# A change to a kernel

A Trainium2 kernel in Tile. Each change is traced through the code before it is run; then its result is given, and at the end why.

## The inputs

From the reference program:

~~~python
D_MODEL = 1024
BATCH = 1
SEQ = 512
DEPTH = 2
GRID_W = 64
CTX_LEN = 256
HEAD_DIM = 64
BRANCH_WIDTH = D_MODEL // 2
FOURIER_GROUP_DIM = 64
FOURIER_GROUPS = BRANCH_WIDTH // FOURIER_GROUP_DIM
CONV_WIDTH = BRANCH_WIDTH
CONV_KERNEL = 31
GQA_Q_HEADS = BRANCH_WIDTH // HEAD_DIM
GQA_GROUP = 4
GQA_KV_HEADS = GQA_Q_HEADS // GQA_GROUP
DIFF_QK_DIM = HEAD_DIM
DIFF_V_DIM = 2 * HEAD_DIM
DIFF_HEADS = BRANCH_WIDTH // DIFF_V_DIM
N_BRANCH = 4
FFN_HIDDEN = -(-8 * D_MODEL // (3 * 256)) * 256
ROPE_BASE = 10000.0
AXIS_ROT_DIM = HEAD_DIM // 2
Q_BLOCK = 128
EPS = 1e-6
LN_EPS = 1e-5
_IN_SIZES = (BRANCH_WIDTH,
             2 * CONV_WIDTH,
             GQA_Q_HEADS * HEAD_DIM,
             GQA_KV_HEADS * HEAD_DIM,
             GQA_KV_HEADS * HEAD_DIM,
             DIFF_HEADS * 2 * DIFF_QK_DIM,
             DIFF_HEADS * 2 * DIFF_QK_DIM,
             DIFF_HEADS * DIFF_V_DIM,
             N_BRANCH * D_MODEL)
IN_COLS = sum(_IN_SIZES)
~~~

The reference program's inputs, by name, type and shape:

~~~text
x: float32 [1, 512, 1024]
c: float32 [1, 1024]
ctx: float32 [1, 256, 1024]
c_ctx: float32 [1024]
w_ada: float32 [2, 1024, 6144]
b_ada: float32 [2, 6144]
norm_mix: float32 [2, 1024]
w_in: float32 [2, 1024, 7936]
w_four: float32 [2, 512, 1024]
conv_w: float32 [2, 31, 512]
conv_b: float32 [2, 512]
conv_ln_g: float32 [2, 512]
conv_ln_b: float32 [2, 512]
w_conv: float32 [2, 512, 1024]
q_norm: float32 [2, 64]
k_norm: float32 [2, 64]
w_gqa: float32 [2, 512, 1024]
lam_q1: float32 [2, 64]
lam_k1: float32 [2, 64]
lam_q2: float32 [2, 64]
lam_k2: float32 [2, 64]
diff_norm: float32 [2, 128]
w_diff: float32 [2, 512, 1024]
w_out: float32 [2, 1024, 1024]
norm_ffn: float32 [2, 1024]
w_ffn1: float32 [2, 1024, 2816]
w_ffn3: float32 [2, 1024, 2816]
w_ffn2: float32 [2, 2816, 1024]
final_norm: float32 [1024]
~~~

## The kernel

This version passes the check below. Parts that the changes do not touch are left out, as marked.

~~~python
import math
from contextlib import ExitStack
import numpy as np
import concourse.bass as bass
import concourse.tile as tile
from concourse import mybir
from concourse.masks import make_identity
from concourse._compat import with_exitstack
F32 = mybir.dt.float32
F32R = mybir.dt.float32r
AF = mybir.ActivationFunctionType
ALU = mybir.AluOpType
AX = mybir.AxisListType
PSUM = bass.MemoryType.PSUM
DRAM = bass.MemoryType.DRAM
P = 128
D = 1024
NC_ = D // P
X = 512
CT = 256
NTOK = X + CT
DEPTH = 2
FF = 2816
NF = FF // P
KT = 31
# ... lines 26 to 29 left out
CO = X + KT - 1
OFF_F, OFF_C, OFF_GQ, OFF_GK, OFF_GV, OFF_DQ, OFF_DK, OFF_DV, OFF_G = (
    0, 512, 1536, 2048, 2176, 2304, 2816, 3328, 3840)
def segs(lo, hi):
    out = []
    if lo < X:
        out.append((lo, min(hi, X), 0))
    if hi > X:
        out.append((max(lo, X), hi, 1))
    return out
@with_exitstack
def block_kernel(ctx: ExitStack, tc: tile.TileContext, x, c, ctx_in, c_ctx, w_ada, b_ada, norm_mix, w_in,
# ... lines 42 to 45 left out
    cp = ctx.enter_context(tc.tile_pool(name="cp", bufs=1))
    hp = ctx.enter_context(tc.tile_pool(name="hp", bufs=1))
    accp = ctx.enter_context(tc.tile_pool(name="accp", bufs=8))
    wp = ctx.enter_context(tc.tile_pool(name="wp", bufs=4))
    tp = ctx.enter_context(tc.tile_pool(name="tp", bufs=3))
    smp = ctx.enter_context(tc.tile_pool(name="smp", bufs=6))
    dp = ctx.enter_context(tc.tile_pool(name="dp", bufs=1, space=DRAM))
    def ttile(n=512, name="t"):
        t = tp.tile([P, 512], F32, tag="t", name=name)
        return t[:, :n]
# ... lines 56 to 67 left out
    cosT = cp.tile([P, X], F32, name="cosT")
    sinT = cp.tile([P, X], F32, name="sinT")
    cols = cp.tile([P, 4, P], F32, name="cols")
    sil = cp.tile([P, NC_, 32], F32, name="sil")
    neglam = cp.tile([P, DEPTH], F32, name="neglam")
    xd = dp.tile([NC_, P, NTOK], F32, name="xd")
    C_BADA, C_NM, C_NF = 0, 96, 112
    mods = {}
# ... lines 76 to 83 stand in the diff
                c0 = b * 2048 + j * 512
                nc.sync.dma_start(w, w_ada[l, k * P:(k + 1) * P, c0:c0 + 512])
                nc.tensor.matmul(pa[32 * j:32 * j + 32, :512], lhsT=sil[:, k, :], rhs=w,
                                 start=(k == 0), stop=(k == NC_ - 1), tile_position=(0, 32 * j))
# ... lines 88 to 94 stand in the diff
            mods[l] = cp.tile([P, 48, 2], F32, tag=f"mod{l}", name=f"mod{l}")
        m = mods[l]
        src = pt[:, :512].rearrange("p (q j r) -> p j q r", q=4, j=4, r=32)[:, :, :, 0:2]
        nc.vector.tensor_copy(m[:, b * 16:(b + 1) * 16, :].rearrange("p (j q) r -> p j q r", j=4), src)
        for r in range(2):
            nc.vector.tensor_add(m[:, b * 16:(b + 1) * 16, r], m[:, b * 16:(b + 1) * 16, r],
                                 cols[:, 0, C_BADA + 48 * l + 16 * b:C_BADA + 48 * l + 16 * (b + 1)])
        def fold(o, cn):
            for r in range(2):
                nc.vector.tensor_scalar(m[:, o:o + 8, r], m[:, o:o + 8, r], 1.0, None, op0=ALU.add)
                nc.vector.tensor_mul(m[:, o:o + 8, r], m[:, o:o + 8, r], cols[:, 0, cn + 8 * l:cn + 8 * l + 8])
        if b == 0:
            fold(8, C_NM)
        if b == 1:
            nc.vector.tensor_scalar(m[:, 16:24, :], m[:, 16:24, :], 0.5, None, op0=ALU.mult)
        if b == 2:
            fold(32, C_NF)
        yield
    xT = []
    with ExitStack() as st:
        ip = st.enter_context(tc.tile_pool(name="ip", bufs=1, reuse_waits="tile"))
        ps = st.enter_context(tc.tile_pool(name="ips", bufs=8, space=PSUM, reuse_waits="tile"))
        rows = [ip.tile([P, P], F32, name=f"rows{g}") for g in range(4)]
# ... lines 118 to 134 left out
        xrow = ip.tile([P, 6, D], F32, name="xrow")
        nc.scalar.dma_start(xrow[:, 0:4], x.rearrange("o (t p) d -> p (o t) d", p=P))
        nc.scalar.dma_start(xrow[:, 4:6], ctx_in.rearrange("o (t p) d -> p (o t) d", p=P))
        for g in (3, 0, 1, 2):
            pc = ps.tile([P, 512], F32, tag="T", name="pc")
# ... lines 140 to 142 left out
        th = smp.tile([P, 16], F32, tag="sil", name="th")
        nc.scalar.activation(th, cols[:, 3, 24:40], AF.Tanh, scale=0.5)
        nc.vector.tensor_scalar(th, th, 0.5, 0.5, op0=ALU.mult, op1=ALU.add)
        for r in range(2):
            nc.vector.tensor_mul(sil[:, :, r], th[:, 8 * r:8 * r + 8], cols[:, 3, 24 + 8 * r:32 + 8 * r])
        nc.vector.tensor_scalar(cols[:, 1:3, 0:4 * KT], cols[:, 1:3, 0:4 * KT], 0.5, None, op0=ALU.mult)
        nc.vector.tensor_scalar(cols[:, 3, 8:24], cols[:, 3, 8:24], 0.5, None, op0=ALU.mult)
        for l in range(DEPTH):
            li = 0.8 - 0.6 * math.exp(-0.3 * l)
            nc.vector.tensor_scalar(col(3, 40 + l), col(3, 40 + l), 1.0 - li, None, op0=ALU.mult)
        for cch in range(NC_):
            xc = accp.tile([P, NTOK], F32, tag="acc", name="xT")
            for lo, hi in ((0, 384), (384, 768)):
                pt = ps.tile([P, 512], F32, tag="T", name="ptx")
                for t in range(lo // P, hi // P):
# ... lines 158 to 164 stand in the diff
        lamv = ip.tile([P, 4, DEPTH, 64], F32, name="lamv")
        for i, v in enumerate((lam_q1, lam_k1, lam_q2, lam_k2)):
            nc.scalar.dma_start(lamv[:, i], v.unsqueeze(0).to_broadcast([P, DEPTH, 64]))
        lq = ip.tile([P, 2, DEPTH, 64], F32, name="lq")
        ls = ip.tile([P, 2, DEPTH], F32, name="ls")
        for i in range(2):
            nc.vector.tensor_mul(lq[:, i], lamv[:, 2 * i], lamv[:, 2 * i + 1])
        nc.vector.reduce_sum(ls, lq, axis=AX.X)
        nc.scalar.activation(ls, ls, AF.Exp)
        nc.vector.tensor_sub(neglam, ls[:, 1], ls[:, 0])
        for l in range(DEPTH):
            li = 0.8 - 0.6 * math.exp(-0.3 * l)
            nc.vector.tensor_scalar(neglam[:, l:l + 1], neglam[:, l:l + 1], -li, None, op0=ALU.add)
    def rstd(stat, n, scale, eps, name="r"):
        v = smp.tile([P, 16], F32, tag="var", name="var")
        nc.vector.tensor_scalar(v[:, :n], stat, scale, eps, op0=ALU.mult, op1=ALU.add)
# ... lines 181 to 187 stand in the diff
            if k == 0:
                nc.scalar.activation(acc, xs[k][:, lo:hi], AF.Square)
            else:
# ... lines 191 to 201 stand in the diff
            hn = ttile(hi - lo, "hn")
            nc.vector.tensor_mul(hn, xs[k][:, lo:hi], pb[:, :hi - lo])
            for a, b, rr in segs(lo, hi):
                nc.vector.tensor_scalar(hn[:, a - lo:b - lo], hn[:, a - lo:b - lo], mod[:, oA + k, rr:rr + 1],
                                        mod[:, oB + k, rr:rr + 1], op0=ALU.mult, op1=ALU.add)
            nc.scalar.copy(h[:, 0, k, lo:hi], hn)
            nc.vector.tensor_sub(h[:, 1, k, lo:hi], hn, h[:, 0, k, lo:hi])
    def wsplit(st, n):
        wh = wp.tile([P, 4, P], F32R, tag="wh", name="wh")
        nc.scalar.copy(wh[:, :n], st[:, :n])
        wl = wp.tile([P, 4, P], F32R, tag="wl", name="wl")
        nc.vector.tensor_sub(wl[:, :n], st[:, :n], wh[:, :n])
        return [(wh[:, i], wl[:, i]) for i in range(n)]
    def wload(W, r0, c0, nk):
        res = []
        for kb in range(0, nk, 4):
            n = min(4, nk - kb)
            s = wp.tile([P, 4, P], F32, tag="ws", name="ws", bufs=3)
            nc.sync.dma_start(s[:, :n], W[r0 + kb * P:r0 + (kb + n) * P, c0:c0 + P].rearrange("(c p) n -> p c n", p=P))
            res += wsplit(s, n)
        return res
    def wload_pair(W, j):
        res = []
        for kb in range(0, NC_, 4):
            s = wp.tile([P, 4, P], F32, tag="ws", name="ws", bufs=3)
            for a in range(2):
                c0 = OFF_GQ + 64 * (j + 4 * a)
                nc.sync.dma_start(s[:, :, 64 * a:64 * a + 64],
                                  W[kb * P:(kb + 4) * P, c0:c0 + 64].rearrange("(c p) n -> p c n", p=P))
            res += wsplit(s, 4)
        return res
    def wload_gqa(W, c0):
        s = wp.tile([P, 4, P], F32, tag="ws", name="ws", bufs=3)
        for a in range(2):
            nc.sync.dma_start(s[64 * a:64 * a + 64],
                              W[256 * a:256 * a + 256, c0:c0 + P].rearrange("(c p) n -> p c n", p=64))
# ... lines 238 to 245 left out
    for l in range(DEPTH):
        last = l == DEPTH - 1
        NT = X if last else NTOK
        nqt = NT // P
        halves = [(0, X)] if last else [(0, 384), (384, 768)]
        kvh = [(0, 384), (384, 768)]
        mod = mods[l]
        cw = 1 + l
        with ExitStack() as st:
            sp = st.enter_context(tc.tile_pool(name="sp", bufs=10 if last else 9, reuse_waits="tile"))
            pp = st.enter_context(tc.tile_pool(name="pp", bufs=1, space=PSUM, reuse_waits="tile"))
            def stile(shape, dt=F32, name="s"):
                n = 1
                for d in shape:
                    n *= d
                t = sp.tile([P, 2 * NTOK], dt, tag="s", name=name)
                v = t[:, :n]
                if len(shape) == 2:
                    v = v.rearrange("p (a b) -> p a b", a=shape[0])
                if len(shape) == 3:
                    v = v.rearrange("p (a b c) -> p a b c", a=shape[0], b=shape[1])
                return v
            def etile(n=NTOK, name="e"):
                t = sp.tile([P, NTOK], F32, tag="e", name=name, bufs=3)
                return t[:, :n]
# ... lines 271 to 282 stand in the diff
                return (lambda k: h[:, 0, k, lo:hi]), (lambda k: h[:, 1, k, lo:hi])
            def gt_tile(n):
                t = sp.tile([P, halves[0][1]], F32, tag="g", name="tg", bufs=2)
                return t[:, :n]
            def unit(ws, lo, hi):
# ... lines 288 to 290 left out
            r52 = [(0, X)] if last else [(0, X), (X, NTOK)]
            NU = X + KT - 1 if last else UB
            NA = X if last else AB
            def utile(n, name):
                return sp.tile([P, NU], F32, tag="u", name=name, bufs=5)[:, :n]
            ubw = [(0, 15), (15 + X, 15 + X + 15)]
            if not last:
                ubw = [(0, 15), (15 + X, CO + 15), (CO + 15 + CT, UB)]
            ub, ca = [], []
            for cch in range(4):
# ... lines 301 to 305 left out
                for lo, hi in r52:
                    pg = unit(wg, lo, hi)
                    tg = ttile(hi - lo, "tg")
                    nc.scalar.activation(tg, pg, AF.Tanh, scale=0.5)
                    pa = unit(wa, lo, hi)
                    uo = 15 + lo if lo < X else CO + 15 + lo - X
                    nc.vector.scalar_tensor_tensor(u[:, uo:uo + hi - lo], tg, 1.0, pa, op0=ALU.add, op1=ALU.mult)
                ub.append(u)
            def conv_taps():
                for cch in range(4):
                    a = utile(NA, "ca")
                    for t in range(KT):
                        u = ub[cch][:, t:t + NA]
                        w = cols[:, cw, 4 * t + cch:4 * t + cch + 1]
                        if t == 0:
                            nc.vector.tensor_scalar(a, u, w, col(3, 4 * l + cch), op0=ALU.mult, op1=ALU.add)
                        else:
                            nc.vector.scalar_tensor_tensor(a, u, w, a, op0=ALU.mult, op1=ALU.add)
                    ca.append(a)
            NR = 384 if not last else 256
            zs = stile([4, NR], name="zs")
            zd = stile([4, NR], name="zd")
            zm = smp.tile([P, 4, 2], F32, tag="zm", name="zm", bufs=1)
            dft = [stile([2, X], name="dft") for _ in range(2)]
# ... lines 330 to 373 left out
            for cch in range(4):
# ... lines 375 to 381 left out
                if not last:
                    po = bank()
                    for kt in range(4, 6):
                        nc.tensor.matmul(po[:, :CT], lhsT=us[kt // 3][:, kt % 3, cch * P:(cch + 1) * P],
                                         rhs=dftb[:, 1 + kt - 4], start=(kt == 4), stop=(kt == 5))
                    nc.scalar.copy(y[:, 0, X:], po[:, :CT])
                    nc.vector.tensor_sub(y[:, 1, X:], po[:, :CT], y[:, 0, X:])
                yhl.append(y)
            macc = []
            def gate_units(b, yh):
                res = []
                for n in range(NC_):
                    box = {}
                    for hi_, (lo, hi) in enumerate(halves):
                        def f(n=n, lo=lo, hi=hi, hi_=hi_, box=box):
                            if hi_ == 0:
# ... lines 398 to 402 left out
                                if b == 0:
                                    macc.append(accp.tile([P, NTOK], F32, tag="acc", name="macc"))
                            pg = unit(box["g"], lo, hi)
                            tg = gt_tile(hi - lo)
                            nc.scalar.activation(tg, pg, AF.Tanh, scale=0.5)
# ... lines 408 to 410 left out
                            if b == 0:
                                nc.vector.scalar_tensor_tensor(m, tg, 1.0, py, op0=ALU.add, op1=ALU.mult)
                            else:
                                nc.vector.scalar_tensor_tensor(tg, tg, 1.0, py, op0=ALU.add, op1=ALU.mult)
                                nc.vector.tensor_add(m, m, tg)
                        res.append(f)
                return res
            four_units = gate_units(0, yhl)
            def rot_rope(src, o):
                rot = ttile(X, "rot")
                for bl in range(4):
                    nc.gpsimd.dma_start(rot[bl * 32:bl * 32 + 32], src[(bl ^ 1) * 32:(bl ^ 1) * 32 + 32, :X])
                nc.vector.tensor_mul(rot, rot, sinT)
                nc.vector.tensor_mul(src[:, :X], src[:, :X], cosT)
                nc.vector.tensor_add(o[:, :X], src[:, :X], rot)
            def split(src, n, name):
                y = stile([2, NTOK], F32R, name)
                nc.scalar.copy(y[:, 0, :n], src[:, :n])
                nc.vector.tensor_sub(y[:, 1, :n], src[:, :n], y[:, 0, :n])
                return y
            def qk_gqa(ws, hs, gcol, isq):
                n = hs[-1][1]
                e = sp.tile([P, NT], F32, tag="qe", name="qe", bufs=1) if isq else etile(name="ke")
                pst = bank()
                for lo, hi in hs:
                    pu = unit(ws, lo, hi)
                    sq = ttile(hi - lo, "sq")
                    nc.scalar.activation(sq, pu, AF.Square)
                    nc.scalar.activation(e[:, lo:hi], pu, AF.Copy, scale=gcol)
                    for t in range(lo // P, hi // P):
                        nc.tensor.matmul(pst[:, 2 * t:2 * t + 2], lhsT=sq[:, t * P - lo:(t + 1) * P - lo], rhs=half2,
# ... lines 442 to 444 left out
                r = rstd(pst[:, :2 * nt], 2 * nt, 1.0 / 64, EPS)
                if isq:
                    rq = smp.tile([P, 12], F32, tag="rq", name="rq", bufs=2)
                    nc.vector.tensor_scalar(rq[:, :2 * nt], r[:, :2 * nt], 0.125, None, op0=ALU.mult)
                    return e, rq
                for lo, hi in hs:
                    pr = bank()
                    for t in range(lo // P, hi // P):
                        for a in range(2):
                            nc.tensor.matmul(pr[64 * a:64 * a + 64, t * P - lo:(t + 1) * P - lo],
                                             lhsT=r[:, 2 * t + a:2 * t + a + 1].to_broadcast([P, 64]), rhs=ident,
                                             start=True, stop=True)
                    nc.vector.tensor_mul(e[:, lo:hi], e[:, lo:hi], pr[:, :hi - lo])
                return split(e, n, "khl")
            def v_tok(ws, store):
                e = etile(name="vf")
                for lo, hi in kvh:
                    nc.scalar.copy(e[:, lo:hi], unit(ws, lo, hi))
                for a, b in ((0, 4), (4, 6)):
                    pv = bank()
# ... lines 465 to 485 stand in the diff
                    b = min(nkt, a + 4)
                    pb = bank()
                    for t in range(a, b):
                        nc.tensor.transpose(pb[:, (t - a) * P:(t - a + 1) * P], e[:, t * P:(t + 1) * P], ident)
                    src = pb[:, :(b - a) * P].rearrange("p (t q) -> p t q", q=P)
                    nc.scalar.copy(pt[:, 0, a:b], src)
                    nc.vector.tensor_sub(pt[:, 1, a:b], src, pt[:, 0, a:b])
                return pt
            def krange(t):
                return (0, NTOK) if t < 4 else (X, CT)
            yc = []
            def conv_ln():
                chs = ca
                accs = [etile(name="cs")]
                rr = [(0, X, 0)] if last else [(0, X, 0), (X, NTOK, CO)]
                s = accs[0]
                for a, b, o in rr:
                    nc.vector.tensor_add(s[:, a:b], chs[0][:, o:o + b - a], chs[1][:, o:o + b - a])
                    for i in (2, 3):
                        nc.vector.tensor_add(s[:, a:b], s[:, a:b], chs[i][:, o:o + b - a])
                vs = etile(name="vs")
                for a, b, o in rr:
                    pm = bank()
                    nc.tensor.matmul(pm[:, :b - a], lhsT=mean1.to_broadcast([P, P]), rhs=s[:, a:b], start=True, stop=True)
                    for i in range(4):
                        nc.vector.tensor_sub(chs[i][:, o:o + b - a], chs[i][:, o:o + b - a], pm[:, :b - a])
                        if i == 0:
                            nc.scalar.activation(vs[:, a:b], chs[i][:, o:o + b - a], AF.Square)
                        else:
                            q = ttile(b - a, "csq")
                            nc.scalar.activation(q, chs[i][:, o:o + b - a], AF.Square)
                            nc.vector.tensor_add(vs[:, a:b], vs[:, a:b], q)
                    pst = bank()
                    nt = (b - a) // P
                    for t in range(nt):
                        nc.tensor.matmul(pst[:, t:t + 1], lhsT=vs[:, a + t * P:a + (t + 1) * P], rhs=ones2[:, 0:1],
                                         start=True, stop=True)
                    r = rstd(pst[:, :nt], nt, 1.0 / 512, LN_EPS)
                    pr = bank()
                    for t in range(nt):
                        nc.tensor.transpose(pr[:, t * P:(t + 1) * P], r[:, t:t + 1].to_broadcast([P, P]), ident)
                    for i in range(4):
# ... lines 528 to 540 stand in the diff
            kg = qk_gqa(wload(w_in[l], 0, OFF_GK, NC_), kvh, col(3, 44 + l), False)
            vg = stile([6, 2, P], F32R, "vg")
            def store_vg(pv, a, b):
                src = pv.rearrange("p (t g d) -> p t g d", g=2, d=64)
                nc.scalar.copy(vg[:, a:b, :, 0:64], src)
                nc.vector.tensor_sub(vg[:, a:b, :, 64:128], src, vg[:, a:b, :, 0:64])
            v_tok(wload(w_in[l], 0, OFF_GV, NC_), store_vg)
            def ytile(name):
                return sp.tile([P, NT], F32, tag="y", name=name, bufs=4)
            def proj_q(j):
                return qk_gqa(wload_pair(w_in[l], j), halves, col(3, 42 + l), True)
            class Filler:
                def __init__(self, units, steps):
                    self.u, self.n, self.steps, self.i, self.d = units, len(units), steps, 0, 0
                def step(self):
                    self.i += 1
                    want = self.n * self.i // self.steps
                    while self.d < want:
                        self.u[self.d]()
# ... lines 560 to 601 stand in the diff
            def qk_diff(c0, hs):
                n = hs[-1][1]
                ws = wload(w_in[l], 0, c0, NC_)
                e = etile(name="qkd")
                for lo, hi in hs:
                    nc.scalar.copy(e[:, lo:hi], unit(ws, lo, hi))
                rot_rope(e, e)
                return split(e, n, "qkd")
            for hd in range(4):
                k = qk_diff(OFF_DK + hd * P, kvh)
                q = qk_diff(OFF_DQ + hd * P, halves)
                v = stile([2, 6, P], F32R, "vd")
                def store_vd(pv, a, b, v=v):
                    src = pv.rearrange("p (t d) -> p t d", d=P)
                    nc.scalar.copy(v[:, 0, a:b], src)
                    nc.vector.tensor_sub(v[:, 1, a:b], src, v[:, 0, a:b])
                v_tok(wload(w_in[l], 0, OFF_DV + hd * P, NC_), store_vd)
                o = ytile("yd")
# ... lines 620 to 634 stand in the diff
                    pt = transp(es[0], nk // P)
                    if t % 4 == 0:
# ... lines 637 to 644 stand in the diff
                    if t % 4 == 3 or t == nqt - 1:
                        lo = (t // 4) * 512
                        n = (t + 1) * P - lo
                        nc.scalar.copy(o[:, lo:lo + n], pvs[:, :n])
                    fill.step()
                for lo, hi in halves:
                    sq = ttile(hi - lo, "osq")
                    nc.scalar.activation(sq, o[:, lo:hi], AF.Square)
                    nt = (hi - lo) // P
                    pst = bank()
                    for t in range(nt):
                        nc.tensor.matmul(pst[:, t:t + 1], lhsT=sq[:, t * P:(t + 1) * P], rhs=ones2[:, 0:1],
                                         start=True, stop=True)
                    r = rstd(pst[:, :nt], nt, 1.0 / P, EPS)
                    pr = bank()
                    for t in range(nt):
# ... lines 661 to 671 stand in the diff
                    for _ in range(2):
                        if ada:
                            try:
                                next(ada[0])
                            except StopIteration:
                                ada.pop(0)
            ydh = [split(y, NT, "ydh") for y in yd]
            dense(gate_units(1, yc))
            dense(gate_units(3, ydh))
        with ExitStack() as st:
            gp = st.enter_context(tc.tile_pool(name="gp", bufs=14, reuse_waits="tile"))
# ... lines 683 to 688 stand in the diff
            for n in range(NC_):
                mg.append(gp.tile([P, 2, NTOK], F32R, tag="g", name="mg"))
            for lo, hi in oh:
                for n in range(NC_):
                    nc.scalar.copy(mg[n][:, 0, lo:hi], macc[n][:, lo:hi])
                    nc.vector.tensor_sub(mg[n][:, 1, lo:hi], macc[n][:, lo:hi], mg[n][:, 0, lo:hi])
            for n in range(NC_):
                xc = accp.tile([P, NTOK], F32, tag="acc", name="xT")
                nc.gpsimd.dma_start(xc[:, :NT], xd[n, :, :NT])
                xT.append(xc)
            def resid(pu, n, lo, hi, og):
                for a, b, rr in segs(lo, hi):
                    nc.vector.scalar_tensor_tensor(xT[n][:, a:b], pu[:, a - lo:b - lo], mod[:, og + n, rr:rr + 1],
                                                   xT[n][:, a:b], op0=ALU.mult, op1=ALU.add)
            h = hp.tile([P, 2, NC_, NTOK], F32R, tag="h", name="h")
            for lo, hi in oh:
                for n in range(NC_):
                    ws = wload(w_out[l], 0, n * P, NC_)
# ... lines 707 to 717 stand in the diff
                for lo, hi in rngs:
                    p1 = fbank()[:, :hi - lo]
                    mm3(p1, w1, lambda k: h[:, 0, k, lo:hi], lambda k: h[:, 1, k, lo:hi])
                    t = gp.tile([P, 512], F32, tag="tf", name="tf", bufs=2)[:, :hi - lo]
                    nc.scalar.activation(t, p1, AF.Silu)
# ... lines 723 to 725 left out
                    nc.scalar.copy(g[:, 0, lo:hi], t)
                    nc.vector.tensor_sub(g[:, 1, lo:hi], t, g[:, 0, lo:hi])
            groups = [list(range(0, 8)), list(range(8, 15)), list(range(15, 22))]
            for gi, grp_ in enumerate(groups):
                gt = []
                for f in grp_:
                    gt.append(gp.tile([P, 2, NTOK], F32R, tag="g", name="g"))
                todo = [([f], halves) for f in grp_]
                if gi == 0 and last:
# ... lines 735 to 737 left out
                for fs, rngs in todo:
                    for f in fs:
                        ffn_up(f, gt[f - grp_[0]], rngs)
                    for _ in range(2):
                        if ada:
                            try:
                                next(ada[0])
                            except StopIteration:
                                ada.pop(0)
# ... lines 747 to 754 left out
            if last:
                gb = gp.tile([P, 2 * NTOK], F32, tag="g", name="gb")[:, :D]
                nc.gpsimd.dma_start(gb, final_norm.unsqueeze(0).to_broadcast([P, D]))
                for lo, hi in oh:
                    nt = (hi - lo) // P
                    acc = ttile(hi - lo, "nacc")
                    for k in range(NC_):
                        if k == 0:
                            nc.scalar.activation(acc, xT[k][:, lo:hi], AF.Square)
# ... lines 764 to 767 left out
                    pst = fbank()
# ... lines 769 to 772 left out
                    for t in range(nt):
                        ot = gp.tile([P, 2 * NTOK], F32, tag="g", name="ot")
                        for q in range(2):
                            pt = fbank()
# ... lines 777 to 785 left out
    row = (tok // 64).astype(np.float32)
# ... lines 787 to 798 left out
        lo = -np.sin(a)
        lo[0] = 1.0 - 2.0 * (np.arange(L) % 2)
# ... lines 801 to 811 left out
def kernel(**inputs):
# ... lines 813 to 817 left out
    for name in _INS + _CONSTS:
        a = np.ascontiguousarray(consts[name] if name in consts else inputs[name])
        arrays[f"in_{name}_dram"] = a
        args.append(nc.dram_tensor(f"in_{name}_dram", a.shape, mybir.dt.from_np(a.dtype), kind="ExternalInput").ap())
    for i, (shape, dtype) in enumerate(_OUTS):
        args.append(nc.dram_tensor(f"out_{i}_dram", shape, mybir.dt.from_np(np.dtype(dtype)), kind="ExternalOutput").ap())
# ... lines 824 to 827 left out
~~~

## The check

Each version is built for the chip and then run in the instruction-level simulator with its race detector on. The run must end, and the outputs must be finite and agree with the reference within bounds. A version can fail by a data race, a semaphore race, a deadlock, NaN or inf, wrong values, a read of memory that it has not written, or a refusal by the build. The simulator fills memory that was never written with NaN and refuses most reads of bytes that still belong to an earlier tile. Tile gives a tile its slot at its first write; tiles of one tag take their slots in the order in which the code first writes them, while other ready work may be reordered; a deadlock over slots is found when the kernel is built. The race detector takes semaphore waits and drains, with what follows from them, as order. Queue order serves between TensorE's matmuls and transposes, except in the row-tile case below; on another engine it does not order a compute instruction's write after an earlier compute instruction's read, whatever the distance. It also counts as data races, when nothing orders them, two engines on one PSUM bank and 32-partition quadrant, reads included; two matmuls from different row tiles of one tiling mode into one bank and quadrant; and two Pool instructions in which different Q7 cores both read or both write the same 16 partitions, the cores being counted from each operand's start partition. A wait on an engine's compute instruction covers its earlier compute instructions. Most reads of SBUF or PSUM bytes last written under another tensor's name are refused, padding included.

## Change 1, to the kernel above

~~~diff
--- before.py
+++ after.py
@@ -76,8 +76,8 @@
     def col(g, i):
         return cols[:, g, i:i + 1]
     psx = ctx.enter_context(ExitStack())
-    def ada_steps(l, b, pool, tag, shape, wtile, pkw={}):
-        pa = pool.tile(shape, F32, tag=tag, name="pa", **pkw)
+    def ada_steps(l, b, ptile, wtile):
+        pa = ptile()
         for k in range(NC_):
             for j in range(4):
                 w = wtile()
@@ -88,7 +88,7 @@
             yield
         row = ttile(name="adarow")
         nc.vector.tensor_copy(row, pa[:, :512])
-        pt = pool.tile(shape, F32, tag=tag, name="pat", **pkw)
+        pt = ptile()
         for q in range(4):
             nc.tensor.transpose(pt[:, q * P:(q + 1) * P], row[:, q * P:(q + 1) * P], ident)
         if b == 0:
@@ -158,7 +158,7 @@
                     nc.tensor.transpose(pt[:, t * P - lo:(t + 1) * P - lo], xrow[:, t, cch * P:(cch + 1) * P], ident)
                 nc.scalar.copy(xc[:, lo:hi], pt[:, :384])
             xT.append(xc)
-        for _ in ada_steps(0, 0, ps, "T", [P, 512], lambda: ip.tile([P, 512], F32, tag="wada", name="wada", bufs=16)):
+        for _ in ada_steps(0, 0, lambda: ps.tile([P, 512], F32, tag="T", name="pa"), lambda: ip.tile([P, 512], F32, tag="wada", name="wada", bufs=16)):
             pass
         nc.scalar.dma_start(cosT, t_cos)
         nc.scalar.dma_start(sinT, t_sin)
@@ -181,7 +181,7 @@
         r = smp.tile([P, 16], F32, tag="rst", name=name)
         nc.gpsimd.tensor_tensor(r[:, :n], v[:, :n], mhalf[:, :n], op=ALU.pow)
         return r
-    def norm_range(pool, xs, h, mod, oA, oB, lo, hi):
+    def norm_range(bank, xs, h, mod, oA, oB, lo, hi):
         nt = (hi - lo) // P
         acc = ttile(hi - lo, "nacc")
         for k in range(NC_):
@@ -191,11 +191,11 @@
                 sq = ttile(hi - lo, "nsq")
                 nc.scalar.activation(sq, xs[k][:, lo:hi], AF.Square)
                 nc.vector.tensor_add(acc, acc, sq)
-        pst = pool.tile([P, 512], F32, tag="T", name="pst")
+        pst = bank()
         for t in range(nt):
             nc.tensor.matmul(pst[:, t:t + 1], lhsT=acc[:, t * P:(t + 1) * P], rhs=ones2[:, 0:1], start=True, stop=True)
         r = rstd(pst[:, :nt], nt, 1.0 / D, EPS)
-        pb = pool.tile([P, 512], F32, tag="T", name="pb")
+        pb = bank()
         for t in range(nt):
             nc.tensor.transpose(pb[:, t * P:(t + 1) * P], r[:, t:t + 1].to_broadcast([P, P]), ident)
         for k in range(NC_):
@@ -271,12 +271,12 @@
             def fbank():
                 return pp.tile([P, 512], F32, tag="f", name="pf", bufs=2)
             def bank():
-                return pp.tile([P, 512], F32, tag="T", name="pT")
+                return pp.tile([P, 512], F32, tag="T", name="pT", bufs=2)
             def sbank():
-                return pp.tile([P, 1024], F32, tag="S", name="pS", bufs=2)
+                return pp.tile([P, 2, NTOK], F32, tag="S", name="pS", bufs=1)
             h = hp.tile([P, 2, NC_, NTOK], F32R, tag="h", name="h")
             for lo, hi in ((0, X), (X, NTOK)):
-                norm_range(pp, xT, h, mod, 8, 0, lo, hi)
+                norm_range(bank, xT, h, mod, 8, 0, lo, hi)
             for k in range(NC_):
                 nc.gpsimd.dma_start(xd[k, :, :NT], xT[k][:, :NT])
             def hh(lo, hi):
@@ -465,21 +465,35 @@
                     for t in range(a, b):
                         nc.tensor.transpose(pv[:, (t - a) * P:(t - a + 1) * P], e[:, t * P:(t + 1) * P], ident)
                     store(pv[:, :(b - a) * P], a, b)
-            def softmax_exp(S, nk, scale, nm, e, ssum):
-                nc.vector.reduce_max(nm, S[:, :nk], axis=AX.X, negate=True)
+            def scores(q, k, t, ko, nk):
+                S = sbank()
+                for a in range(2):
+                    cuts = [0, 512, NTOK] if a == 0 else [0, 256, NTOK]
+                    for c0, c1 in zip(cuts, cuts[1:]):
+                        c1 = min(c1, nk)
+                        if c0 >= c1:
+                            continue
+                        for i, (qi, ki) in enumerate(((0, 0), (1, 0), (0, 1))):
+                            nc.tensor.matmul(S[:, a, c0:c1], lhsT=q[64 * a:64 * a + 64, qi, t * P:(t + 1) * P],
+                                             rhs=k[64 * a:64 * a + 64, ki, ko + c0:ko + c1],
+                                             start=(i == 0), stop=(i == 2))
+                return S
+            def softmax_exp(S, nk, scale):
+                nm = smp.tile([P, 2], F32, tag="nm", name="nm")
+                ss = smp.tile([P, 2], F32, tag="ss", name="ss")
+                nc.vector.reduce_max(nm, S[:, :, :nk], axis=AX.X, negate=True)
                 if isinstance(scale, float):
                     nc.vector.tensor_scalar(nm, nm, scale, None, op0=ALU.mult)
                 else:
                     nc.vector.tensor_mul(nm, nm, scale)
-                nc.scalar.activation(e, S[:, :nk], AF.Exp, bias=nm, scale=scale, accum_out=ssum)
-            def scores(q, k, a, t, ko, nk):
-                S = sbank()
-                for c0 in range(0, nk, 512):
-                    c1 = min(nk, c0 + 512)
-                    for i, (qi, ki) in enumerate(((0, 0), (1, 0), (0, 1))):
-                        nc.tensor.matmul(S[:, c0:c1], lhsT=q[64 * a:64 * a + 64, qi, t * P:(t + 1) * P],
-                                         rhs=k[64 * a:64 * a + 64, ki, ko + c0:ko + c1], start=(i == 0), stop=(i == 2))
-                return S
+                es = []
+                for a in range(2):
+                    e = etile(nk, "e")
+                    sc = scale if isinstance(scale, float) else scale[:, a:a + 1]
+                    nc.scalar.activation(e, S[:, a, :nk], AF.Exp, bias=nm[:, a:a + 1], scale=sc, accum_out=ss[:, a:a + 1])
+                    es.append(e)
+                nc.vector.reciprocal(ss, ss)
+                return es, ss
             def transp(e, nkt):
                 pt = stile([2, 6, P], F32R, "pt")
                 for a in range(0, nkt, 4):
@@ -528,13 +542,18 @@
                         v = chs[i][:, o:o + b - a]
                         nc.vector.tensor_mul(v, v, pr[:, :b - a])
                 for i in range(4):
-                    y = stile([2, NTOK], F32R, "yc")
                     for a, b, o in rr:
                         v = chs[i][:, o:o + b - a]
                         nc.scalar.activation(v, v, AF.Identity, scale=col(3, 8 + 4 * l + i), bias=col(3, 16 + 4 * l + i))
                         t = ttile(b - a, "ct")
                         nc.scalar.activation(t, v, AF.Tanh)
                         nc.vector.scalar_tensor_tensor(v, t, 1.0, v, op0=ALU.add, op1=ALU.mult)
+            def conv_split():
+                rr = [(0, X, 0)] if last else [(0, X, 0), (X, NTOK, CO)]
+                for i in range(4):
+                    y = stile([2, NTOK], F32R, "yc")
+                    for a, b, o in rr:
+                        v = ca[i][:, o:o + b - a]
                         nc.scalar.copy(y[:, 0, a:b], v)
                         nc.vector.tensor_sub(y[:, 1, a:b], v, y[:, 0, a:b])
                     yc.append(y)
@@ -560,42 +579,39 @@
                         self.d += 1
             yg = []
             qn = proj_q(0)
-            fill = Filler(four_units, 8 * nqt)
+            fill = Filler(four_units, 4 * nqt)
             for j in range(4):
                 qe, rq = qn
                 q = split(qe, NT, "qhl")
                 y = ytile("yg")
                 yg.append(y)
-                for a in range(2):
-                    pvs = {}
-                    for t in range(nqt):
-                        ko, nk = krange(t)
-                        S = scores(q, kg, a, t, ko, nk)
-                        nm = smp.tile([P, 1], F32, tag="nm", name="nm")
-                        ss = smp.tile([P, 1], F32, tag="ss", name="ss")
-                        e = etile(nk, "eg")
-                        softmax_exp(S, nk, rq[:, 2 * t + a:2 * t + a + 1], nm, e, ss)
-                        nc.vector.reciprocal(ss, ss)
-                        nc.vector.tensor_scalar(e, e, ss, None, op0=ALU.mult)
-                        pt = transp(e, nk // P)
-                        if t % 4 == 0:
-                            pvs = pp.tile([P, 512], F32, tag="pv", name="pv", bufs=1)
-                        k0 = ko // P
-                        nkt_ = nk // P
-                        for kt in range(nkt_):
-                            for w in range(2):
-                                nc.tensor.matmul(pvs[:, (t % 4) * P:(t % 4 + 1) * P], lhsT=vg[:, k0 + kt, a],
-                                                 rhs=pt[:, w, kt], start=(kt == 0 and w == 0),
-                                                 stop=(kt == nkt_ - 1 and w == 1))
-                        if t % 4 == 3 or t == nqt - 1:
-                            lo = (t // 4) * 512
-                            n = (t + 1) * P - lo
-                            tb = ttile(n, "pvb")
-                            nc.scalar.copy(tb[0:64], pvs[64:128, :n])
-                            nc.vector.tensor_add(y[64 * a:64 * a + 64, lo:lo + n], tb[0:64], pvs[0:64, :n])
-                        fill.step()
-                    if a == 0 and j < 3:
+                for t in range(nqt):
+                    ko, nk = krange(t)
+                    S = scores(q, kg, t, ko, nk)
+                    es, ss = softmax_exp(S, nk, rq[:, 2 * t:2 * t + 2])
+                    if t % 2 == 0:
+                        pvs = pp.tile([P, 512], F32, tag="pv", name="pv", bufs=1)
+                    k0, nkt_ = ko // P, nk // P
+                    for a in range(2):
+                        nc.vector.tensor_scalar(es[a], es[a], ss[:, a:a + 1], None, op0=ALU.mult)
+                        pt = transp(es[a], nkt_)
+                        c0 = a * 256 + (t % 2) * P
+                        for w in range(2):
+                            for kt in range(nkt_):
+                                nc.tensor.matmul(pvs[:, c0:c0 + P], lhsT=vg[:, k0 + kt, a], rhs=pt[:, w, kt],
+                                                 start=(kt == 0 and w == 0), stop=(kt == nkt_ - 1 and w == 1))
+                    if t % 2 == 1:
+                        lo = (t - 1) * P
+                        tb = ttile(512, "pvb")
+                        nc.scalar.copy(tb[0:64], pvs[64:128])
+                        for a in range(2):
+                            nc.vector.tensor_add(y[64 * a:64 * a + 64, lo:lo + 256], tb[0:64, 256 * a:256 * a + 256],
+                                                 pvs[0:64, 256 * a:256 * a + 256])
+                    fill.step()
+                    if t == 1 and j < 3:
                         qn = proj_q(j + 1)
+            conv_taps()
+            conv_ln()
             ygh = [split(y, NT, "ygh") for y in yg]
             yd = []
             fill = Filler(gate_units(2, ygh), 4 * nqt)
@@ -620,15 +636,8 @@
                 yd.append(o)
                 for t in range(nqt):
                     ko, nk = krange(t)
-                    es = []
-                    ss = smp.tile([P, 2], F32, tag="ss2", name="ss2")
-                    for a in range(2):
-                        S = scores(q, k, a, t, ko, nk)
-                        nm = smp.tile([P, 1], F32, tag="nm", name="nm")
-                        e = etile(nk, "ed")
-                        softmax_exp(S, nk, 0.125, nm, e, ss[:, a:a + 1])
-                        es.append(e)
-                    nc.vector.reciprocal(ss, ss)
+                    S = scores(q, k, t, ko, nk)
+                    es, ss = softmax_exp(S, nk, 0.125)
                     nc.vector.tensor_mul(ss[:, 1:2], ss[:, 1:2], neglam[:, l:l + 1])
                     nc.scalar.activation(es[1], es[1], AF.Copy, scale=ss[:, 1:2])
                     nc.vector.scalar_tensor_tensor(es[0], es[0], ss[:, 0:1], es[1], op0=ALU.mult, op1=ALU.add)
@@ -637,8 +646,8 @@
                         pvs = pp.tile([P, 512], F32, tag="pv", name="pv", bufs=1)
                     k0 = ko // P
                     nkt_ = nk // P
-                    for kt in range(nkt_):
-                        for i, (vi, pi) in enumerate(((0, 0), (0, 1), (1, 0))):
+                    for i, (vi, pi) in enumerate(((0, 0), (1, 0), (0, 1))):
+                        for kt in range(nkt_):
                             nc.tensor.matmul(pvs[:, (t % 4) * P:(t % 4 + 1) * P], lhsT=v[:, vi, k0 + kt],
                                              rhs=pt[:, pi, kt], start=(kt == 0 and i == 0),
                                              stop=(kt == nkt_ - 1 and i == 2))
@@ -661,11 +670,10 @@
                         nc.tensor.transpose(pr[:, t * P:(t + 1) * P], r[:, t:t + 1].to_broadcast([P, P]), ident)
                     nc.vector.scalar_tensor_tensor(o[:, lo:hi], o[:, lo:hi], col(3, 40 + l),
                                                    pr[:, :hi - lo], op0=ALU.mult, op1=ALU.mult)
-            conv_taps()
-            conv_ln()
+            conv_split()
             ada = []
             if l == 0:
-                ada = [ada_steps(0, b, pp, "S", [P, 1024], lambda: etile(512, "wada"), {"bufs": 2}) for b in (1, 2)]
+                ada = [ada_steps(0, b, lambda: sbank().rearrange("p a b -> p (a b)"), lambda: etile(512, "wada")) for b in (1, 2)]
             def dense(units):
                 for f in units:
                     f()
@@ -683,6 +691,8 @@
             pf = st.enter_context(tc.tile_pool(name="pf", bufs=1, space=PSUM, reuse_waits="tile"))
             def fbank():
                 return pf.tile([P, 512], F32, tag="f", name="pf", bufs=5)
+            def tbank():
+                return pf.tile([P, 512], F32, tag="T", name="pT", bufs=2)
             mg = []
             xT = []
             oh = [(0, 256), (256, 512)] if last else [(0, X), (X, NTOK)]
@@ -707,11 +717,11 @@
                     pu = fbank()[:, :hi - lo]
                     mm3(pu, ws, lambda k: mg[k][:, 0, lo:hi], lambda k: mg[k][:, 1, lo:hi])
                     resid(pu, n, lo, hi, 16)
-                norm_range(pf, xT, h, mod, 32, 24, lo, hi)
+                norm_range(tbank, xT, h, mod, 32, 24, lo, hi)
             ada = []
             if not last:
-                ada = [ada_steps(l + 1, b, pf, "ada", [P, 512],
-                                 lambda: gp.tile([P, 512], F32, tag="wada", name="wada", bufs=4), {"bufs": 1}) for b in range(3)]
+                ada = [ada_steps(l + 1, b, lambda: pf.tile([P, 512], F32, tag="ada", name="pa"),
+                                 lambda: gp.tile([P, 512], F32, tag="wada", name="wada", bufs=4)) for b in range(3)]
             def ffn_up(f, g, rngs):
                 w1 = wload(w_ffn1[l], 0, f * P, NC_)
                 w3 = wload(w_ffn3[l], 0, f * P, NC_)
~~~

### Trace

1. Hunks in diff order.
 - `ada_steps`: takes `ptile`/`wtile` factories; PSUM tiles `pa` and `pt` come from the caller.
 - Setup call: tag "T" in pool `ps`, shape [P, 512], unchanged.
 - `norm_range`: takes a `bank` factory for `pst` and `pb`.
 - `bank()`: tag "T" gets `bufs=2`. `sbank()`: [P, 1024] with 2 bufs becomes [P, 2, NTOK] with 1.
 - `scores`: both heads `a` go into one S tile, split by `cuts`. `softmax_exp`: both heads at once, `nm` and `ss` [P, 2].
 - `conv_ln`: loses the y split, which becomes `conv_split`.
 - GQA loop: t outside, a inside; `pvs` covers two t by two a; `proj_q` runs at t == 1; `conv_taps` and `conv_ln` move up.
 - Diff loop: new calls, and the order of i and kt is swapped. `conv_split` stands at the old conv place.
 - ada in the mixer: `sbank()` flattened. FFN: `tbank` with 2 bufs, "ada" with the pool default of 1.

2. PSUM space. A partition has 8 banks of 2 KiB. In `pp`: "f" 2 banks, "T" 2, "pv" 1, and "S" 2 * 768 * 4 = 6144 bytes = 3 banks. The sum is 8, so it fits exactly. In `pf`: "f" 5, "T" 2, "ada" 1, again 8. Setup is unchanged. No refusal for space.

3. `ada_steps`. In the mixer `pa` is [P, 1536] flattened, of which `pa[:, :512]` is written: bank 0 of the slot. `row` copies it out before `pt` is first written, so one slot suffices and no cycle forms. The matmuls use `tile_position=(0, 32 * j)`: row position 0 throughout and column tiles on separate quadrants. `src = pt[:, :512]` reads only what the four transposes wrote. This closes.

4. `norm_range`. `pst` is read by `rstd`, then `pb` is written; two slots serve. `lo, hi` spans at most 512 columns, one bank. Closed.

5. `scores`, column map. In fp32 columns of S, a=0 starts at 0 and a=1 at 768. For t=0, `krange` gives (0, 768).
 - a=0, cuts [0, 512, 768]: c 0..512 is tile columns 0..512, bank 0; c 512..768 is tile columns 512..768, bank 1, its lower half.
 - a=1, cuts [0, 256, 768]: c 0..256 is tile columns 768..1024, bank 1, its upper half; c 256..768 is 1024..1536, bank 2.
 Does any matmul cross a bank? No: the cuts fall at 512 and 1024. The rhs width is at most 512.

6. `scores`, accumulation flags. In bank 1 the a=0 group of three matmuls ends before the a=1 group's `start=(i == 0)` clears the bits. Clearing touches bits and not data, so the a=0 sums stay. The values would be right in program order.

7. `scores`, row tiles. Which rows of the array do these matmuls use? `lhsT=q[64 * a:64 * a + 64, ...]` and `rhs=k[64 * a:64 * a + 64, ...]` start at partition 0 for a=0 and at 64 for a=1, each with K=64. By the Trainium skill's "TensorE: Matmul & The Clock Gate", the row position follows the operands' start partition. So they are two different row tiles of the same size, with M=128 columns in both, one tiling mode. The output has 128 partitions, all four quadrants.
 The last a=0 matmul (tile columns 512..768, i=2) and the first a=1 matmul (tile columns 768..1024, i=0) both write bank 1 in every quadrant. What stands between them? Nothing: they are adjacent on the TensorE queue, with no reader of S between. The skill's "PSUM — Partial Sum Buffer" says different row tiles may not access one bank at the same time, that software has to synchronize them, and that such writes raise an error or give wrong sums. Queue order is excepted by the check for exactly this pair. Does Tile add a wait? Its same-bank tracking gives two TensorE instructions queue order only, and asks for a separate PSUM tile for each row tile. Here both row tiles share the single tile S.

8. Could the old code's form hide the same pair? There each call took its own `sbank()` of two whole banks for one a, so two row tiles never met in one live tile. When a slot was reused, the reduce_max and Exp reads stood between them. The new layout loses that separation.

9. Which trips? t=0..3 in both layers have nk=768, so bank 1 is shared. For t=4, 5 in layer 0, nk=256: a=0 writes columns 0..256 in bank 0, a=1 writes 768..1024 in bank 1, and the second cut of each is skipped by `c0 >= c1`. Those trips are clean. The first trip, j=0 and t=0, already has the pair. The diff loop has it again.

10. `softmax_exp`. `nm` [P, 2] comes from `S[:, :, :nk]` reduced over the last axis; all those columns are written for nk=768 and nk=256. `rq[:, 2 * t:2 * t + 2]` matches the old index 2t+a. Both Exps depend on `nm`, hence follow the DVE read of S, so those two engines do not meet in a bank. `ss` is filled by the two `accum_out`, then inverted. Legal and ordered by data.

11. Slots of tag "e", bufs=3. Two `es` tiles live, and one more is free for the next t. `conv_ln` wants `cs` and `vs`, after the GQA tiles are done. `proj_q` takes tag "qe"; `split(qe)` has read the old one before t=1. `rq` has two slots, for j and j+1. No cycle appears.

12. `pvs`. Columns c0 = a*256 + (t%2)*128 cover 0..512 over t even and odd. Each group is complete before the next starts, and K=128 leaves no row tiling. nqt is 4 or 6, even, so the last pair is evacuated at t=3 or 5. `tb[0:64, 256a:256a+256]` and `pvs[0:64, ...]` match, and y receives lo..lo+256. Fill steps: 4*nqt calls match `4 * nqt`.

13. Conv. `ca` lives in tag "u" with 5 slots. Four `ub` leave one, `ca[0]` takes it and each finished `ub` frees the next. The printed diff phase takes no "u" tile, and `ca` keeps its slots until `conv_split`, which appends to `yc` before `gate_units(1, yc)`. The diff loop's swapped i and kt order still starts at i=0, kt=0 and stops at i=2, last kt.

14. Weighing. No refusal or slot cycle is visible at build. The certain fault is step 7: in the first score computation two row tiles write bank 1 of S with nothing but queue order between them. Values and slots otherwise hold. The race detector is forecast to report a data race on PSUM there.

Verdict before the run: it fails with a data race (chance of passing: 4 in 100).

### Result

The version failed with a data race.

~~~text
PsumBankConflict: PSUM bank conflict (core 0): PE WRITE(pS_1763) and the earlier PE WRITE(pS_1763) both use PSUM bank 5, partitions 0-31, and nothing orders them: the earlier instruction is PE instruction #972 and engine PE is only synchronized with PE instructions through #942. PSUM collision: two Tensor Engine matmuls from different row tiles (stationary operands at SBUF partitions 0 and 64, tiling mode 64x128) write the same PSUM bank quadrant (partitions 0-127 and 0-127) without ordering. The PE array runs different row tiles of one tiling mode concurrently; on trn2 this is NRT error 1004 (PSUM_COLLISION) at 4 or more fp32 columns per matmul and silently wrong sums at 1-2 columns.
Prior Instruction I-1769 :  PE Matmult out=[dt.float32@pS_1763_set+512:[[1536, 128], [1, 256]]] in=[dt.float32r@khl_1586_set+1280:[[1536, 64], [1, 256]], dt.float32r@qhl_1759_set:[[1536, 64], [1, 128]]] start_tensor_calc=False stop_tensor_calc=True tile_size=(64, 128) tile_position=(0, 0) 
Current Instruction I-1770 :  PE Matmult out=[dt.float32@pS_1763_set+768:[[1536, 128], [1, 256]]] in=[dt.float32r@khl_1586_set+98304:[[1536, 64], [1, 256]], dt.float32r@qhl_1759_set+98304:[[1536, 64], [1, 128]]] start_tensor_calc=True stop_tensor_calc=False tile_size=(64, 128) tile_position=(64, 0) 
~~~

## Trying a fix

Step 7 found this fault. I-1769 is head 0's last matmul, 256 columns from pS_1763+512; I-1770 is head 1's first, from +768. Their row tiles, (0, 0) and (64, 0), share physical bank 5, with PE synchronized only through #942, not #972. Each head needs its own two banks.

~~~diff
--- before.py
+++ after.py
@@ -272,7 +272,7 @@
                 return pp.tile([P, 512], F32, tag="f", name="pf", bufs=2)
             def bank():
-                return pp.tile([P, 512], F32, tag="T", name="pT", bufs=2)
+                return pp.tile([P, 512], F32, tag="T", name="pT", bufs=1)
             def sbank():
-                return pp.tile([P, 2, NTOK], F32, tag="S", name="pS", bufs=1)
+                return pp.tile([P, 2, 1024], F32, tag="S", name="pS", bufs=1)
             h = hp.tile([P, 2, NC_, NTOK], F32R, tag="h", name="h")
             for lo, hi in ((0, X), (X, NTOK)):
@@ -469,5 +469,5 @@
                 S = sbank()
                 for a in range(2):
-                    cuts = [0, 512, NTOK] if a == 0 else [0, 256, NTOK]
+                    cuts = [0, 512, NTOK]
                     for c0, c1 in zip(cuts, cuts[1:]):
                         c1 = min(c1, nk)
~~~

Head 0 now writes banks 0 and 1 of S, head 1 banks 2 and 3; with cuts at 512 no matmul crosses a bank. The pool holds f 2, T 1, pv 1, S 4: eight banks. One T slot was enough for the kernel before the change, and each printed T tile is read out before the next is written. The next S waits for both Exps. What remains is a later fault in the moved convolution or the diff loop, hidden by this early stop. Chance of passing: 86 in 100.

The patched version passed the check.

The run confirms that four banks for `S` and one `T` slot fit, build and pass with right values; the patched version was not run on a chip. The patch cures the fault by giving each head its own banks. It gives up the second `T` slot and the packing of `S` into three banks. Cutting `fbank()` to one slot instead would likely keep `T` at two, though some of its uses are left out. The forecast's later fault did not appear.

## Why change 1 failed

The rule that decides the case stands in the message and on the PSUM page alike: different row tiles of one tiling mode may not write one bank and quadrant at once, and software must order them. Before the change each head's call of `scores` took its own `sbank()` tile, so the two row tiles never met in one live tile, and when a slot was reused, the reduce_max and Exp reads stood between them. A chip would be harmed: the page measured a collision error for writes of this width.

The trace in hindsight. Step 7 decided it, with the column map of step 5, and both hold. Step 8 rightly names the separate S tiles that protected the old form.

The first result already settled step 2 and the build side of step 11: the build gave a program, so space and slots were accepted. The failing run did not show the softmax, `pvs` and conv code of steps 10, 12 and 13 to be right. The patched version leaves that code as it was, apart from the layout of S and the number of T slots, and passes in the simulator, which bears those steps out there. Step 13 rested partly on left-out lines.

To carry over. When a change packs outputs of several matmuls into one PSUM tile, map each output to its bank and each operand's start partition to its row tile. Writes from two different row tiles of one tiling mode into one bank and quadrant need an order beyond the TensorE queue, even at disjoint columns.
